# A change to a kernel

A Trainium2 kernel in Tile. Each change is traced through the code before it is run; then its result is given, and at the end why.

## The inputs

From the reference program:

~~~python
D_MODEL = 1024
BATCH = 1
SEQ = 512
DEPTH = 1
HEAD_DIM = 64
N_HEADS_A = 8
N_HEADS_B = 8
WIDTH_A = N_HEADS_A * HEAD_DIM
WIDTH_B = N_HEADS_B * HEAD_DIM
ROPE_DIM = HEAD_DIM // 4
ROPE_THETA = 500000.0
IDX_HEADS = 8
IDX_DIM = 64
TOPK_MAX = 256
BLOCK_Q = 128
D_FF = 4 * D_MODEL
EPS = 1e-6
IN_SPLITS = (WIDTH_A, WIDTH_A, WIDTH_A,
             WIDTH_B, WIDTH_B, WIDTH_B,
             IDX_HEADS * IDX_DIM, IDX_DIM,
             IDX_HEADS,
             D_MODEL, D_MODEL)
IN_COLS = sum(IN_SPLITS)
kernel_name = "hybrid_dsa_stickbreaking_sqrelu_block"
_drawn_inputs = setup_inputs
def setup_inputs(seed: int = 0) -> dict:
    key = jax.random.key(seed)
    ks = jax.random.split(key, 16)
    f32 = jnp.float32
    nrm = lambda k, shape, fan_in: jax.random.normal(k, shape, f32) * (fan_in ** -0.5)
    gain = lambda k: 1.0 + 0.05 * jax.random.normal(k, (DEPTH, D_MODEL), f32)
    return {
        "x": jax.random.normal(ks[0], (BATCH, SEQ, D_MODEL), f32),
        "c": jax.random.normal(ks[1], (BATCH, D_MODEL), f32),
        "w_ada": nrm(ks[2], (DEPTH, D_MODEL, 6 * D_MODEL), D_MODEL),
        "b_ada": 0.01 * jax.random.normal(ks[3], (DEPTH, 6 * D_MODEL), f32),
        "g_pre_mix": gain(ks[4]),
        "w_in": nrm(ks[5], (DEPTH, D_MODEL, IN_COLS), D_MODEL),
        "w_up_a": nrm(ks[6], (DEPTH, WIDTH_A, D_MODEL), WIDTH_A),
        "w_up_b": nrm(ks[7], (DEPTH, WIDTH_B, D_MODEL), WIDTH_B),
        "w_out": nrm(ks[8], (DEPTH, D_MODEL, D_MODEL), D_MODEL),
        "g_post_mix": gain(ks[9]),
        "g_pre_ffn": gain(ks[10]),
        "w_ff1": nrm(ks[11], (DEPTH, D_MODEL, D_FF), D_MODEL),
        "w_ff2": nrm(ks[12], (DEPTH, D_FF, D_MODEL), D_FF),
        "g_post_ffn": gain(ks[13]),
    }
def setup_inputs(seed=0):
    import zlib
    import numpy as np
    out = dict(_drawn_inputs(seed))
    spreads = {}
    factors = {'b_ada': 2.92}
    for name, (base, spread) in spreads.items():
        noise = np.random.default_rng([zlib.crc32(name.encode()), seed]).standard_normal(out[name].shape)
        drawn = base * np.exp(spread * noise) if base else spread * noise
        out[name] = __import__('jax').numpy.asarray(drawn.astype(out[name].dtype))
    for name, factor in factors.items():
        out[name] = (out[name] * factor).astype(out[name].dtype)
    return out
~~~

## The kernel

This version passes the check below.

~~~python
from contextlib import ExitStack
import concourse.bass as bass
import concourse.tile as tile
from concourse import mybir
from concourse.masks import make_identity
F32 = mybir.dt.float32
F32R = mybir.dt.float32r
BF16 = mybir.dt.bfloat16
AF = mybir.ActivationFunctionType
ALU = mybir.AluOpType
AX = mybir.AxisListType
P = 128
D = 1024
L = 512
NT = L // P
KT = D // P
HD = 64
NH = 8
FF = 4096
MF = FF // P
TOPK = 128
EPS = 1e-6
VA1 = 512 - HD - NH
VREST = (512 - VA1 + 512) // 2
V_CUTS = ((0, 3), (3, 6), (6, 8))
IDX_SCALE = (HD ** -0.5) * (NH ** -0.5)
QK_SCALE = HD ** -0.5
FILL = -3.0e38
SENT = -3.4e38
OFF = -1.0e30
ISC0 = (0, 0, 256, 640)
MSK0 = (0, 128, 384, 768)
PT_STRIDE = 384
PT_WORDS = 3 * PT_STRIDE + L
WBUF = 4
LAST = 4
EARLY = 4
EVAC = 3
ORDER = "bbggbggbaagggg"
AHEAD = 2
ROWS = 6
IDX_GAP = 1
TOP_GAP = (1, 1, 1)
LAG_A, LAG_B, V_LAG, QK_LAG = 3, 4, 2, 2
GAP_A = (1, 2, 2, 2)
GAP_B = (1, 2, 2, 2)
MANUAL = {mybir.EngineType.PE}
BANKS = {"mm": 2, "s": 3, "o": 1, "tr": 2}
WARM = (0, 0, 12, 50)
def layer_kernel(tc, x, ada, vecs, rope, w_first, w_v, w_b, w_a, w_gate, w_up, w_out, w_ff1, w_ff2, out):
    nc = tc.nc
    es = ExitStack()
    with es:
        per = es.enter_context(tc.tile_pool(name="per", bufs=1))
        psum = es.enter_context(tc.tile_pool(name="psum", bufs=2, space=bass.MemoryType.PSUM))
        cnt = [0]
        def uid(name):
            cnt[0] += 1
            return f"{name}_{cnt[0]}"
        csilu = per.tile([P, KT], F32, name="csilu")
        vec = per.tile([P, 88], F32, name="vec")
        nc.sync.dma_start(vec, vecs)
        ropet = per.tile([P, NT, 16], F32, name="ropet")
        nc.scalar.dma_start(ropet, rope)
        identr = per.tile([P, P], F32R, name="identr")
        identb = per.tile([P, P], BF16, name="identb")
        with tc.tile_pool(name="eye", bufs=1) as eye:
            ident0 = eye.tile([P, P], F32, name="ident0")
            make_identity(nc, ident0)
            nc.vector.tensor_copy(identr, ident0)
            nc.vector.tensor_copy(identb, ident0)
        ident = identr.bitcast(F32)
        strict = per.tile([P, P], BF16, name="strict")
        nc.gpsimd.memset(strict, 0.0)
        nc.gpsimd.affine_select(out=strict, in_=strict, pattern=[[-1, P]], compare_op=ALU.is_gt,
                                fill=OFF, base=0, channel_multiplier=1)
        zero = per.tile([P, 1], F32, name="zero")
        nc.gpsimd.memset(zero, 0.0)
        eps = per.tile([P, 1], F32, name="eps")
        nc.gpsimd.memset(eps, EPS)
        mod = per.tile([P, 48], F32, name="mod")
        g1 = per.tile([P, KT], F32, name="g1")
        g2 = per.tile([P, KT], F32, name="g2")
        ga = per.tile([P, 2 * KT], F32, name="ga")
        def stage(src, w=D):
            st = per.tile([P, D], F32, name=uid("st"), tag="st", bufs=3)
            nc.sync.dma_start(st[:, :w], src)
            return st
        def split(dst_hi, dst_lo, src):
            nc.scalar.activation(dst_hi, src, AF.Copy)
            nc.vector.tensor_tensor(dst_lo, src, dst_hi.bitcast(F32), op=ALU.subtract)
        wmore = []
        turn, wturn = [0], [0]
        def wload(src, w=D):
            st = stage(src, w)
            pool, tag, nb = per, "", WBUF
            if wmore:
                wturn[0] = (wturn[0] + 1) % (WBUF + 1)
                if wturn[0] == 0:
                    pool, tag, nb = wmore[0], "x", 1
            hi = pool.tile([P, D], F32R, name=uid("whi"), tag="whi" + tag, bufs=nb)
            lo = pool.tile([P, D], F32R, name=uid("wlo"), tag="wlo" + tag, bufs=nb)
            split(hi[:, :w], lo[:, :w], st[:, :w])
            return hi, lo
        def scaled_gain(dst, j, g0):
            nc.vector.scalar_tensor_tensor(dst, mod[:, j:j + 1], 1.0, vec[:, g0:g0 + 1], op0=ALU.add, op1=ALU.mult)
        def gated_gain(i, j, g0):
            nc.vector.tensor_tensor(ga[:, i:i + 1], mod[:, j:j + 1], vec[:, g0:g0 + 1], op=ALU.mult)
        def bank(tag, dt=F32):
            return psum.tile([P, 512], dt, name=uid(tag), tag=tag, bufs=BANKS[tag])
        def mm(o, lhsT, rhs, start, stop):
            nc.tensor.matmul(o, lhsT, rhs, start=start, stop=stop)
        def mm3(o, s_hi, s_lo, m_hi, m_lo, first, last):
            mm(o, s_hi, m_hi, first, False)
            mm(o, s_hi, m_lo, False, False)
            mm(o, s_lo, m_hi, False, last)
        cb = []
        def rows_of(dst, cols, copy):
            for i in range(2):
                ps = bank("tr")
                for j in range(4):
                    k = 4 * i + j
                    nc.tensor.transpose(ps[:, j * P:(j + 1) * P], cols[:, k:k + 1].to_broadcast([P, P]), ident)
                copy(dst[:, i * 512:(i + 1) * 512], ps)
        def small(w=1):
            return per.tile([P, w], F32, name=uid("sm"), tag=f"small{w}", bufs=12 if w == 1 else 4)
        def rstd_of(parts):
            r = parts[0]
            if len(parts) == 2:
                r = small()
                nc.vector.tensor_tensor(r, parts[0], parts[1], op=ALU.add)
            nc.scalar.activation(r, r, AF.Sqrt, scale=1.0 / D, bias=eps)
            nc.vector.reciprocal(r, r)
            return r
        flip = [0]
        def evac(dst, src):
            flip[0] += 1
            if flip[0] % EVAC:
                nc.scalar.activation(dst, src, AF.Copy)
            else:
                nc.vector.tensor_copy(dst, src)
        h_es = ExitStack()
        hpool = h_es.enter_context(tc.tile_pool(name="hT", bufs=1))
        hTh = [hpool.tile([P, L], F32R, name=f"hTh{k}") for k in range(KT)]
        hTl = [hpool.tile([P, L], F32R, name=f"hTl{k}") for k in range(KT)]
        u_es = ExitStack()
        up = u_es.enter_context(tc.tile_pool(name="u8", bufs=1))
        def slot(name, dt=F32, a=4):
            t = up.tile([P, 2048], dt, name=uid(name), tag="u8", bufs=6)
            return t.rearrange("p (a b) -> p a b", a=a)
        def half_slot(name, dt=F32):
            return up.tile([P, 1024], dt, name=uid(name), tag="u4", bufs=4)
        s_es = ExitStack()
        sp = s_es.enter_context(tc.tile_pool(name="start", bufs=1, side="right"))
        def first_ada(j):
            st = sp.tile([P, D], F32, name=uid("sa"), tag="sa", bufs=6)
            nc.sync.dma_start(st, ada[j])
            return st
        def ada_dot(j, st):
            nc.vector.tensor_tensor_reduce(out=st, in0=st, in1=cb[0], scale=1.0, scalar=vec[:, j:j + 1],
                                           op0=ALU.mult, op1=ALU.add, accum_out=mod[:, j:j + 1])
        def ada_cols(j):
            ada_dot(j, stage(ada[j]))
        xs = [slot(f"xs{i}", a=2) for i in range(2)]
        xv = x.rearrange("(t p) d -> t p d", p=P)
        for t in range(NT):
            nc.sync.dma_start(xs[t // 2][:, t % 2, :], xv[t])
        m_es = ExitStack()
        m_es.enter_context(tc.manual_schedule(engines={mybir.EngineType.DVE, mybir.EngineType.Activation, mybir.EngineType.PE}))
        ccol = vec[:, 80:88]
        nc.scalar.activation(csilu, ccol, AF.Sigmoid)
        nc.vector.tensor_tensor(csilu, csilu, ccol, op=ALU.mult)
        warm = small()
        nc.scalar.activation(warm, csilu[:, 0:1], AF.Sqrt, scale=0.0, bias=eps)
        cb.append(sp.tile([P, D], F32, name="cb"))
        rows_of(cb[0], csilu, nc.vector.tensor_copy)
        junk = sp.tile([P, D], BF16, name="junk")
        for t in range(NT):
            xt = xs[t // 2][:, t % 2, :]
            ss = small()
            nc.scalar.activation(junk, xt, AF.Square, accum_out=ss)
            r = rstd_of([ss])
            nc.vector.tensor_scalar(xt, xt, r, None, op0=ALU.mult)
        qi = slot("qi")
        acc_q = [None, bank("mm"), bank("mm"), bank("s")]
        acc_k = [bank("s"), bank("s"), bank("o"), bank("tr")]
        wfirst = {}
        def prepare(k):
            sc, sh = first_ada(8 + k), first_ada(k)
            st = stage(w_first[k])
            ada_dot(8 + k, sc)
            ada_dot(k, sh)
            scaled_gain(g1[:, k:k + 1], 8 + k, 48 + k)
            pt = bank("tr")
            for t in range(NT):
                nc.tensor.transpose(pt[:, t * P:(t + 1) * P], xs[t // 2][:, t % 2, k * P:(k + 1) * P], ident)
                for _ in range(WARM[t] if k == 0 else 0):
                    mm(acc_k[3][:, :P], identb, identb, True, True)
            hi = per.tile([P, D], F32R, name=uid("whi"), tag="whi", bufs=WBUF)
            lo = per.tile([P, D], F32R, name=uid("wlo"), tag="wlo", bufs=WBUF)
            split(hi, lo, st)
            hf = sp.tile([P, L], F32, name=uid("hf"), tag="hf", bufs=2)
            nc.scalar.activation(hf, pt, AF.Identity, scale=g1[:, k:k + 1], bias=mod[:, k:k + 1])
            split(hTh[k], hTl[k], hf)
            wfirst[k] = hi, lo
        prepare(0)
        for k in range(KT):
            if k + 1 < KT:
                prepare(k + 1)
            hi, lo = wfirst[k]
            for acc, cs in ((acc_q, slice(0, 512)), (acc_k, slice(512, D))):
                for t in range(NT):
                    if acc[t] is not None:
                        ts = slice(t * P, (t + 1) * P)
                        mm3(acc[t], hTh[k][:, ts], hTl[k][:, ts], hi[:, cs], lo[:, cs], k == 0, k == KT - 1)
        m_es.close()
        isc = slot("isc", a=1)[:, 0]
        kw = isc[:, 1152:1152 + NT * (HD + NH)].rearrange("p (t d) -> p t d", t=NT)
        for t in range(1, NT):
            nc.scalar.activation(qi[:, t - 1], acc_q[t], AF.Copy)
        va = slot("va")
        def first_out(t, ps):
            nc.vector.tensor_copy(kw[:, t, :HD], ps[:, :HD])
            nc.vector.tensor_scalar(kw[:, t, HD:], ps[:, HD:HD + NH], IDX_SCALE, None, op0=ALU.mult)
            nc.scalar.activation(va[:, t, :VA1], ps[:, HD + NH:], AF.Copy)
        for t in range(NT):
            first_out(t, acc_k[t])
        s_es.close()
        t_es = ExitStack()
        tp = t_es.enter_context(tc.tile_pool(name="tmp", bufs=1, side="right"))
        def row(name, dt=F32):
            return tp.tile([P, 512], dt, name=uid(name), tag="row", bufs=ROWS)
        def pt_tile(e):
            return tp.tile([P, PT_WORDS], F32, name=uid("pT"), tag=f"pT{e}")
        def do_rope(v, nh, t0=0):
            nt = NT - t0
            co = ropet[:, t0:, None, 0:8].to_broadcast([P, nt, nh, 8])
            si = ropet[:, t0:, None, 8:16].to_broadcast([P, nt, nh, 8])
            n = nt * nh * 8
            v1, v2 = v[:, :, :, 0:8], v[:, :, :, 8:16]
            ra, rb = row("ra"), row("rb")
            a, b, d, e = (r[:, i * 256:i * 256 + n].rearrange("p (t h d) -> p t h d", t=nt, h=nh)
                          for r in (ra, rb) for i in range(2))
            nc.vector.tensor_tensor(a, v1, co, op=ALU.mult)
            nc.vector.tensor_tensor(b, v2, si, op=ALU.mult)
            nc.vector.tensor_tensor(d, v2, co, op=ALU.mult)
            nc.vector.tensor_tensor(e, v1, si, op=ALU.mult)
            nc.vector.tensor_tensor(v1, a, b, op=ALU.subtract)
            nc.vector.tensor_tensor(v2, d, e, op=ALU.add)
        def q_parts(src):
            s = tp.tile([P, NT, 2, HD], F32R, name=uid("qs"), tag="qs")
            nt = src.shape[1]
            split(s[:, NT - nt:, 0, :], s[:, NT - nt:, 1, :], src)
            return s
        def k_parts(src):
            s = tp.tile([P, NT, 3, HD], F32R, name=uid("ks"), tag="ks")
            split(s[:, :, 0, :], s[:, :, 1, :], src)
            nc.scalar.activation(s[:, :, 2, :], s[:, :, 0, :].bitcast(F32), AF.Copy)
            return s
        def q_pair():
            return tp.tile([P, 2, L], F32R, name=uid("qT"), tag="qT", bufs=2)
        def k_pair():
            return tp.tile([P, 4, L], F32R, name=uid("kT"), tag="kT", bufs=2)
        def turned(dst, s, i, t0=0):
            ps = bank("tr", F32R)
            for t in range(t0, NT):
                nc.tensor.transpose(ps[:, t * P:(t + 1) * P], s[:, t, i:i + 2].rearrange("p a d -> p (a d)"), identr)
            evac(dst[:, t0 * P:], ps[:, t0 * P:].bitcast(F32))
        def scores(q, kk, b, more=False):
            n = max(256, (b + 1) * P)
            ps = bank("s")
            mm(ps[:, :n], q[:, b * P:(b + 1) * P], kk[:, 0, :n], True, False)
            mm(ps[:, :n], q[:, b * P:(b + 1) * P], kk[:, 1, :n], False, not more)
            return ps
        mask = tp.tile([P, 1280], BF16, name="mask")
        nc.gpsimd.memset(mask[:, :P], 0.0)
        nc.gpsimd.affine_select(out=mask[:, :P], in_=mask[:, :P], pattern=[[-1, P]], compare_op=ALU.is_ge,
                                fill=OFF, base=0, channel_multiplier=1)
        tasks = []
        now = [0]
        tens = {}
        def spawn(gen, delay=0):
            tasks.append([now[0] + delay, gen])
        def tick():
            now[0] += 1
            for task in list(tasks):
                if task[0] <= now[0]:
                    try:
                        task[0] = now[0] + next(task[1])
                    except StopIteration:
                        tasks.remove(task)
        def indexer():
            do_rope(kw[:, :, None, :HD], 1)
            s = k_parts(kw[:, :, :HD])
            do_rope(qi[:, :NT - 1].rearrange("p t (h d) -> p t h d", h=NH), NH, 1)
            yield 2
            kk = tp.tile([P, 2, L], F32R, name="kTi")
            for i in range(2):
                turned(kk[:, i], s, i)
            head = lambda h: q_parts(qi[:, :NT - 1, h * HD:(h + 1) * HD])
            s = head(0)
            yield 2
            prev = None
            for h in range(NH + 1):
                q = None
                if h < NH:
                    q = tp.tile([P, L], F32R, name=uid("qTi"), tag="qTi", bufs=2)
                    turned(q, s, 0, 1)
                    if h + 1 < NH:
                        s = head(h + 1)
                    yield 1
                if prev is not None:
                    for b in range(1, NT):
                        n = (b + 1) * P
                        ps = scores(prev, kk, b)
                        r = row("rel")
                        nc.scalar.activation(r[:, :n], ps[:, :n], AF.Relu)
                        dst = isc[:, ISC0[b]:ISC0[b] + n]
                        w = kw[:, b, HD + h - 1:HD + h]
                        if h == 1:
                            nc.vector.tensor_scalar(dst, r[:, :n], w, None, op0=ALU.mult)
                        else:
                            nc.vector.scalar_tensor_tensor(dst, r[:, :n], w, dst, op0=ALU.mult, op1=ALU.add)
                    yield IDX_GAP
                prev = q
            for b in range(1, NT):
                dg = isc[:, ISC0[b] + b * P:ISC0[b] + (b + 1) * P]
                nc.gpsimd.affine_select(out=dg, in_=dg, pattern=[[-1, P]], compare_op=ALU.is_ge,
                                        fill=FILL, base=0, channel_multiplier=1)
            for i in range(TOPK // 8):
                for b in range(1, NT):
                    cur = isc[:, ISC0[b]:ISC0[b] + (b + 1) * P]
                    m8 = small(8)
                    nc.vector.max(out=m8, in_=cur)
                    nc.vector.match_replace(out=cur, in_to_replace=m8, in_values=cur, imm_value=SENT)
                    yield TOP_GAP[b - 1]
            for b in range(1, NT):
                n = (b + 1) * P
                nc.vector.tensor_scalar(mask[:, MSK0[b]:MSK0[b] + n], isc[:, ISC0[b]:ISC0[b] + n],
                                        -3.3e38, OFF, op0=ALU.is_gt, op1=ALU.mult)
            tens["mask"] = True
        def unit(hp, b, qk, v_src, rows, pT, lag, close):
            n = (b + 1) * P
            ps = [rows(qk[e][0], qk[e][1], b) for e in range(2)]
            yield lag
            while hp and f"v{rows.__name__}{hp - 1}" not in tens:
                yield 1
            for e in range(2):
                tr = bank("tr")
                for j in range(b + 1):
                    nc.tensor.transpose(tr[:, j * P:(j + 1) * P], ps[e][:, j * P:(j + 1) * P], ident)
                src = tr[:, :n].rearrange("p (j q) -> p j q", q=P)
                if b * P + (b + 1) * PT_STRIDE <= PT_WORDS:
                    dst = pT[e][:, b * P:b * P + (b + 1) * PT_STRIDE].rearrange("p (j q) -> p j q", q=PT_STRIDE)
                    evac(dst[:, :, :P], src)
                else:
                    dst = pT[e][:, b * P:b * P + b * PT_STRIDE].rearrange("p (j q) -> p j q", q=PT_STRIDE)
                    evac(dst[:, :, :P], src[:, :b])
                    evac(pT[e][:, b * P + b * PT_STRIDE:b * P + b * PT_STRIDE + P], src[:, b])
            if b < NT - 1:
                return
            yield V_LAG
            o = bank("o")
            for j in range(NT):
                for e in range(2):
                    h = 2 * hp + e
                    mm(o[e * HD:(e + 1) * HD, j * P:], v_src[:, j, h * HD:(h + 1) * HD],
                       pT[e][:, j * PT_STRIDE + j * P:j * PT_STRIDE + L], j == 0, j == NT - 1)
            close(hp, o)
            tens[f"v{rows.__name__}{hp}"] = True
        def attend(key, v_src, rows, lag, gap, close):
            for hp in range(NH // 2):
                while f"{key}{hp}" not in tens:
                    yield 1
                yield QK_LAG
                pT = [pt_tile(e) for e in range(2)]
                for b in range(NT):
                    spawn(unit(hp, b, tens[f"{key}{hp}"], v_src, rows, pT, lag, close))
                    yield gap[b]
        def rows_a(q, kk, b):
            n = (b + 1) * P
            ps = scores(q, kk, b)
            nm, sm = small(), small()
            p = row("p")
            nc.vector.tensor_tensor_reduce(out=p[:, :n], in0=ps[:, :n], in1=mask[:, MSK0[b]:MSK0[b] + n], scale=-1.0,
                                           scalar=3.0e38, op0=ALU.add, op1=ALU.min, accum_out=nm)
            nc.scalar.activation(p[:, :n], p[:, :n], AF.Exp, scale=-1.0, bias=nm, accum_out=sm)
            nc.vector.reciprocal(sm, sm)
            nc.vector.tensor_scalar(p[:, :n], p[:, :n], sm, None, op0=ALU.mult)
            return p
        def rows_b(q, kk, b):
            n = (b + 1) * P
            ps = scores(q, kk, b, True)
            mm(ps[:, b * P:n], identb, strict, False, True)
            a, be = row("a"), row("be")
            nc.scalar.activation(a[:, :n], ps[:, :n], AF.Sigmoid, scale=-1.0)
            nc.scalar.activation(be[:, :n], ps[:, :n], AF.Sigmoid)
            nc.vector.tensor_tensor_scan(a[:, n - 1::-1], a[:, n - 1::-1], zero.to_broadcast([P, n]), 1.0,
                                         op0=ALU.mult, op1=ALU.add)
            nc.vector.tensor_tensor(be[:, :n - 1], be[:, :n - 1], a[:, 1:n], op=ALU.mult)
            return be
        srcs = [(w_v[g, i, :, :(k1 - k0) * VREST], (k1 - k0) * VREST) for g in range(2) for i, (k0, k1) in enumerate(V_CUTS)]
        feeds = {"b": iter(w_b[i] for i in range(8)), "g": iter(w_gate[i] for i in range(8)), "a": iter(w_a[i] for i in range(8))}
        for kind in ORDER:
            srcs += [(next(feeds[kind]), D) for _ in range({"b": 2, "g": 1, "a": 4}[kind])]
        for m in range(KT):
            srcs += [(w_gate[KT + m], D), (w_up[m], D)]
        ready = []
        def wnext(i=[0]):
            while len(ready) < min(len(srcs), i[0] + 1 + AHEAD):
                ready.append(wload(*srcs[len(ready)]))
            i[0] += 1
            return ready[i[0] - 1]
        def cols_T(w):
            hi, lo = w
            ps = bank("mm")
            for k in range(KT):
                cs = slice(k * P, (k + 1) * P)
                mm3(ps, hi[:, cs], lo[:, cs], hTh[k], hTl[k], k == 0, k == KT - 1)
                if k % 2 and k < KT - 1:
                    yield
            return ps
        def pair_b(hp):
            qq = q_pair()
            kk = k_pair()
            ps = yield from cols_T(wnext())
            for e in range(2):
                r, o = slice(e * HD, (e + 1) * HD), slice((1 - e) * HD, (2 - e) * HD)
                nc.scalar.activation(qq[r, e], ps[r], AF.Copy, scale=QK_SCALE)
                nc.vector.scalar_tensor_tensor(qq[o, e], ps[r], QK_SCALE, qq[r, e].bitcast(F32), op0=ALU.mult, op1=ALU.subtract)
            yield
            ps = yield from cols_T(wnext())
            for e in range(2):
                r, o = slice(e * HD, (e + 1) * HD), slice((1 - e) * HD, (2 - e) * HD)
                nc.scalar.activation(kk[r, 2 * e], ps[r], AF.Copy)
                nc.scalar.activation(kk[o, 2 * e + 1], ps[r], AF.Copy)
                nc.vector.tensor_tensor(kk[r, 2 * e + 1], ps[r], kk[r, 2 * e].bitcast(F32), op=ALU.subtract)
                evac(kk[o, 2 * e], kk[r, 2 * e + 1].bitcast(F32))
            yield
            tens[f"b{hp}"] = [(qq[:, e], kk[:, 2 * e:2 * e + 2]) for e in range(2)]
        def project(dst, scale):
            ws = [wnext(), wnext()]
            for t in range(NT):
                ts = slice(t * P, (t + 1) * P)
                ps = bank("mm")
                for k in range(KT):
                    hi, lo = ws[k // 4]
                    cs = slice((k % 4) * 256, (k % 4 + 1) * 256)
                    mm3(ps[:, :256], hTh[k][:, ts], hTl[k][:, ts], hi[:, cs], lo[:, cs], k == 0, k == KT - 1)
                    if k == 3:
                        yield
                nc.scalar.activation(dst[:, t], ps[:, :256], AF.Copy, scale=scale)
                if t == NT - 1:
                    do_rope(dst.rearrange("p t (h d) -> p t h d", h=4), 4)
                yield
        def project_v(g, outs):
            ws = [wnext() for _ in V_CUTS]
            for t in range(NT):
                ts = slice(t * P, (t + 1) * P)
                ps = bank("mm")
                for i, (k0, k1) in enumerate(V_CUTS):
                    hi, lo = ws[i]
                    for k in range(k0, k1):
                        cs = slice((k - k0) * VREST, (k - k0 + 1) * VREST)
                        mm3(ps[:, :VREST], hTh[k][:, ts], hTl[k][:, ts], hi[:, cs], lo[:, cs], k == 0, k == KT - 1)
                        if k == 3:
                            yield
                for dst, d0, s0, w in outs:
                    nc.scalar.activation(dst[:, t, d0:d0 + w], ps[:, s0:s0 + w], AF.Copy)
                yield
        def prep_a(g):
            qa, ka = tens[f"p{g}"]
            for hp in (2 * g, 2 * g + 1):
                while hp > 1 and f"vrows_a{hp - 2}" not in tens:
                    yield 1
                q, kk = q_pair(), k_pair()
                for e in range(2):
                    cs = slice((hp % 2) * P + e * HD, (hp % 2) * P + (e + 1) * HD)
                    qs, ks = q_parts(qa[:, :, cs]), k_parts(ka[:, :, cs])
                    yield 2
                    turned(q[:, e], qs, 0)
                    for i in range(2):
                        turned(kk[:, 2 * e + i], ks, i)
                    yield 1
                while "mask" not in tens or "vrows_b3" not in tens:
                    yield 1
                tens[f"a{hp}"] = [(q[:, e], kk[:, 2 * e:2 * e + 2]) for e in range(2)]
        def main_stream():
            vb = tens["vb"]
            r = 512 - VA1
            yield from project_v(0, ((va, VA1, 0, r), (vb, 0, r, VREST - r)))
            yield from project_v(1, ((vb, VREST - r, 0, VREST),))
            nb = ng = na = 0
            for kind in ORDER:
                if kind == "b":
                    yield from pair_b(nb)
                    nb += 1
                elif kind == "g":
                    ps = yield from cols_T(wnext())
                    nc.scalar.activation(tens["sga"][ng // 4][:, ng % 4], ps, AF.Copy)
                    ng += 1
                    yield
                else:
                    qa = half_slot("qa").rearrange("p (t d) -> p t d", t=NT)
                    ka = half_slot("ka").rearrange("p (t d) -> p t d", t=NT)
                    yield from project(qa, QK_SCALE)
                    yield from project(ka, 1.0)
                    tens[f"p{na}"] = (qa, ka)
                    spawn(prep_a(na))
                    na += 1
        def close_b(hp, o):
            if "ob" not in tens:
                tens["ob"] = slot("ob")
            nc.scalar.activation(tens["ob"][:, hp], o, AF.Copy)
        def close_a(hp, o):
            if "oah" not in tens:
                tens["oah"], tens["oal"] = slot("oah", F32R), slot("oal", F32R)
            split(tens["oah"][:, hp], tens["oal"][:, hp], o)
        tens["vb"] = slot("vb")
        tens["sga"] = [slot("sga") for _ in range(2)]
        order_es = ExitStack()
        order_es.enter_context(tc.manual_schedule(engines=MANUAL))
        spawn(indexer())
        spawn(attend("b", tens["vb"], rows_b, LAG_B, GAP_B, close_b))
        spawn(attend("a", va, rows_a, LAG_A, GAP_A, close_a))
        for _ in main_stream():
            tick()
        while tasks:
            tick()
        order_es.close()
        t_es.close()
        m_es = ExitStack()
        mp = m_es.enter_context(tc.tile_pool(name="merged", bufs=1, side="right"))
        mgh = [mp.tile([P, L], F32R, name=f"mgh{m}") for m in range(KT)]
        mgl = [mp.tile([P, L], F32R, name=f"mgl{m}") for m in range(KT)]
        obh = [half_slot("obh", F32R).rearrange("p (a b) -> p a b", a=2) for _ in range(2)]
        obl = [half_slot("obl", F32R).rearrange("p (a b) -> p a b", a=2) for _ in range(2)]
        obh, obl = ([t[:, i] for t in o for i in range(2)] for o in (obh, obl))
        for i in range(4):
            split(obh[i], obl[i], tens["ob"][:, i])
        oah, oal = ([tens[n][:, i] for i in range(4)] for n in ("oah", "oal"))
        cb[0] = mp.tile([P, D], F32, name="cb2")
        rows_of(cb[0], csilu, evac)
        def drain(gen):
            while True:
                try:
                    next(gen)
                except StopIteration as e:
                    return e.value
        gsl = slot("mrg")
        for m in range(KT):
            pg = drain(cols_T(wnext()))
            sgb, ta = gsl[:, 2 * (m % 2)], gsl[:, 2 * (m % 2) + 1]
            nc.scalar.activation(sgb, pg, AF.Sigmoid)
            hi, lo = wnext()
            pa, pb = bank("s"), bank("s")
            for ps, oh, ol, c0 in ((pb, obh, obl, 512), (pa, oah, oal, 0)):
                for k in range(4):
                    cs = slice(c0 + k * P, c0 + (k + 1) * P)
                    mm3(ps, hi[:, cs], lo[:, cs], oh[k], ol[k], k == 0, k == 3)
            nc.vector.tensor_tensor(sgb, pb, sgb, op=ALU.mult)
            sga = tens["sga"][m // 4][:, m % 4]
            nc.scalar.activation(sga, sga, AF.Sigmoid)
            nc.vector.tensor_tensor(ta, pa, tens["sga"][m // 4][:, m % 4], op=ALU.mult)
            nc.vector.tensor_tensor(sgb, sgb, ta, op=ALU.add)
            split(mgh[m], mgl[m], sgb)
            ada_cols(32 + m)
            scaled_gain(g2[:, m:m + 1], 32 + m, 64 + m)
            ada_cols(24 + m)
            ada_cols(16 + m)
            gated_gain(m, 16 + m, 56 + m)
        u_es.close()
        h_es.close()
        def residual(pool, ys, xt, gb, done_half):
            jk = pool.tile([P, 512], BF16, name=uid("jk"), tag="jk")
            yg = pool.tile([P, D], F32, name=uid("yg"), tag="yg", bufs=2)
            parts = []
            for n in range(2):
                cs = slice(n * 512, (n + 1) * 512)
                ss = small()
                nc.scalar.activation(jk, ys[n], AF.Square, accum_out=ss)
                nc.vector.tensor_tensor(yg[:, cs], ys[n], gb[:, cs], op=ALU.mult)
                parts.append(ss)
            r = rstd_of(parts)
            for n in range(2):
                cs = slice(n * 512, (n + 1) * 512)
                nc.vector.scalar_tensor_tensor(xt[:, cs], yg[:, cs], r, xt[:, cs], op0=ALU.mult, op1=ALU.add)
                done_half(n, cs)
        x1p = es.enter_context(tc.tile_pool(name="x1p", bufs=1))
        x1 = [x1p.tile([P, D], F32, name=f"x1_{t}") for t in range(NT)]
        for t in range(NT):
            nc.gpsimd.dma_start(x1[t], xv[t])
        wmore.append(x1p)
        h2_es = ExitStack()
        h2p = h2_es.enter_context(tc.tile_pool(name="h2p", bufs=1))
        h2h = h2p.tile([P, KT, L], F32R, name="h2h")
        h2l = h2p.tile([P, KT, L], F32R, name="h2l")
        w_es = ExitStack()
        wp = w_es.enter_context(tc.tile_pool(name="wres", bufs=1))
        ga1b = wp.tile([P, D], F32, name="ga1b")
        rows_of(ga1b, ga[:, :KT], evac)
        wo = []
        for k in range(KT):
            if k < WBUF:
                wo.append(wload(w_out[k]))
            else:
                st = stage(w_out[k])
                hi = wp.tile([P, D], F32R, name=f"woh{k}")
                lo = wp.tile([P, D], F32R, name=f"wol{k}")
                split(hi, lo, st)
                wo.append((hi, lo))
        for t in range(NT):
            ts = slice(t * P, (t + 1) * P)
            tag = ("mm", "s")[t % 2]
            ys = [bank(tag), bank(tag)]
            for n in range(2):
                cs = slice(n * 512, (n + 1) * 512)
                for k in range(KT):
                    hi, lo = wo[k]
                    mm3(ys[n], mgh[k][:, ts], mgl[k][:, ts], hi[:, cs], lo[:, cs], k == 0, k == KT - 1)
            sq = []
            def half_sq(n, cs):
                jk = wp.tile([P, 512], BF16, name=uid("jk"), tag="jk")
                ss = small()
                nc.scalar.activation(jk, x1[t][:, cs], AF.Square, accum_out=ss)
                sq.append(ss)
            residual(wp, ys, x1[t], ga1b, half_sq)
            r = rstd_of(sq)
            xn = wp.tile([P, D], F32, name=uid("xn"), tag="yg", bufs=2)
            for n in range(2):
                nc.vector.tensor_scalar(xn[:, n * 512:(n + 1) * 512], x1[t][:, n * 512:(n + 1) * 512], r, None, op0=ALU.mult)
                pt = bank("tr")
                for i in range(4):
                    k = 4 * n + i
                    nc.tensor.transpose(pt[:, i * P:(i + 1) * P], xn[:, k * P:(k + 1) * P], ident)
                hf = wp.tile([P, 4, P], F32, name=uid("h2f"), tag="h2f", bufs=2)
                ks = slice(4 * n, 4 * n + 4)
                nc.vector.tensor_tensor(hf, pt.rearrange("p (a b) -> p a b", a=4),
                                        g2[:, ks].unsqueeze(2).to_broadcast([P, 4, P]), op=ALU.mult)
                nc.vector.tensor_tensor(hf, hf, mod[:, 24 + 4 * n:28 + 4 * n].unsqueeze(2).to_broadcast([P, 4, P]), op=ALU.add)
                split(h2h[:, ks, ts], h2l[:, ks, ts], hf)
        w_es.close()
        m_es.close()
        u2p = es.enter_context(tc.tile_pool(name="u2p", bufs=1, side="right"))
        u2 = [u2p.tile([P, L], F32, name=f"u2_{m}") for m in range(MF)]
        f2p = es.enter_context(tc.tile_pool(name="f2p", bufs=1, side="right"))
        ga2b = f2p.tile([P, D], F32, name="ga2b")
        cb[0] = f2p.tile([P, D], F32, name="cb3")
        rows_of(cb[0], csilu, evac)
        def ff1(m, w, t0, t1):
            hi, lo = w
            turn[0] += 1
            ps = bank(("mm", "s", "o", "mm", "s", "s")[turn[0] % 6])
            cs = slice(t0 * P, t1 * P)
            for k in range(KT):
                ws = slice(k * P, (k + 1) * P)
                mm3(ps[:, cs], hi[:, ws], lo[:, ws], h2h[:, k, cs], h2l[:, k, cs], k == 0, k == KT - 1)
            nc.scalar.activation(u2[m][:, cs], ps[:, cs], AF.Relu)
            nc.vector.tensor_tensor(u2[m][:, cs], u2[m][:, cs], u2[m][:, cs], op=ALU.mult)
        ws = [wload(w_ff1[m]) for m in range(EARLY)]
        for h in range(2):
            for m in range(EARLY):
                ff1(m, ws[m], 2 * h, 2 * h + 2)
        for m in range(EARLY, MF):
            ff1(m, wload(w_ff1[m]), 0, NT)
            if m % 2 and m >= MF - 2 * KT:
                i = (m - MF + 2 * KT) // 2
                ada_cols(40 + i)
                gated_gain(KT + i, 40 + i, 72 + i)
        rows_of(ga2b, ga[:, KT:], evac)
        accs = [[bank(a), bank(b)] for a, b in (("tr", "tr"), ("mm", "mm"), ("s", "s"), ("s", "o"))]
        def ff2(t, k, uw, ns):
            (uh, ul), (hi, lo) = uw
            ts = slice(t * P, (t + 1) * P)
            f, l = k == 0, k == MF - 1
            for s, w, first, last in ((uh, hi, f, False), (uh, lo, False, False), (ul, hi, False, l)):
                for n in ns:
                    mm(accs[t][n], s[:, ts], w[:, n * 512:(n + 1) * 512], first, last)
        def operands(k):
            w = wload(w_ff2[k])
            uh = f2p.tile([P, L], F32R, name=uid("uh"), tag="uh", bufs=5)
            ul = f2p.tile([P, L], F32R, name=uid("ul"), tag="ul", bufs=5)
            split(uh, ul, u2[k])
            return (uh, ul), w
        for k in range(MF - LAST):
            uw = operands(k)
            for t in range(NT):
                ff2(t, k, uw, (0, 1))
        uws = [operands(k) for k in range(MF - LAST, MF)]
        ov = out.rearrange("(t p) d -> t p d", p=P)
        for t in range(NT):
            for n in range(2):
                for i in range(LAST):
                    ff2(t, MF - LAST + i, uws[i], (n,))
            def store(n, cs):
                (nc.sync, nc.scalar)[n].dma_start(ov[t][:, cs], x1[t][:, cs])
            residual(f2p, accs[t], x1[t], ga2b, store)
        h2_es.close()
_OUT = ((L, D), "float32")
def _tiles(w, cols=P):
    import numpy as np
    k, n = w.shape
    return np.ascontiguousarray(
        w.reshape(k // P, P, n // cols, cols).transpose(2, 1, 0, 3).reshape(n // cols, P, (k // P) * cols))
def _quads(w):
    import numpy as np
    return np.ascontiguousarray(w.reshape(2, 4, P, 256).transpose(0, 2, 1, 3).reshape(2, P, D))
def _layout(inputs):
    import numpy as np
    a = {k: np.asarray(v) for k, v in inputs.items()}
    w_in = a["w_in"][0]
    cut = np.cumsum([0, 512, 512, 512, 512, 512, 512, 512, 64, 8, 1024, 1024])
    qa, ka, va, qb, kb, vb, qi, ki, wi, gta, gtb = (w_in[:, cut[i]:cut[i + 1]] for i in range(11))
    first = np.concatenate([qi, ki, wi, va[:, :VA1]], axis=1).reshape(KT, P, D)
    rest = np.concatenate([va[:, VA1:], vb], axis=1).reshape(KT, P, 2, VREST)
    w_v = np.zeros((2, 3, P, 3 * VREST), np.float32)
    for g in range(2):
        for i, (k0, k1) in enumerate(V_CUTS):
            w_v[g, i, :, :(k1 - k0) * VREST] = rest[k0:k1, :, g].transpose(1, 0, 2).reshape(P, (k1 - k0) * VREST)
    cols = lambda v: v.reshape(-1, P).T
    vecs = np.concatenate([cols(a["b_ada"][0]), cols(a["g_pre_mix"][0]), cols(a["g_post_mix"][0]),
                           cols(a["g_pre_ffn"][0]), cols(a["g_post_ffn"][0]),
                           cols(a["c"][0])], axis=1)
    pos = np.arange(L, dtype=np.float32)
    inv = (np.float32(500000.0) ** (-np.arange(0, 16, 2, dtype=np.float32) / np.float32(16))).astype(np.float32)
    ang = pos[:, None] * inv[None, :]
    rope = np.concatenate([np.cos(ang), np.sin(ang)], axis=1).reshape(NT, P, 16).transpose(1, 0, 2)
    arrays = {
        "x": a["x"][0],
        "ada": a["w_ada"][0].T.reshape(48, P, D),
        "vecs": vecs,
        "rope": rope,
        "w_first": first,
        "w_v": w_v,
        "w_b": np.stack([_tiles(qb), _tiles(kb)], axis=1).reshape(8, P, D),
        "w_a": np.concatenate([_quads(w[:, g * 256:(g + 1) * 256]) for g in range(2) for w in (qa, ka)], axis=0),
        "w_gate": np.concatenate([_tiles(gta), _tiles(gtb)], axis=0),
        "w_up": np.concatenate([_tiles(a["w_up_a"][0]), _tiles(a["w_up_b"][0])], axis=2),
        "w_out": a["w_out"][0].reshape(KT, P, D),
        "w_ff1": _tiles(a["w_ff1"][0]),
        "w_ff2": a["w_ff2"][0].reshape(MF, P, D),
    }
    return {k: np.ascontiguousarray(v) for k, v in arrays.items()}
def kernel(**inputs):
    import numpy as np
    import concourse.bacc as bacc
    from concourse.bass_utils import run_bass_kernel_spmd
    arrays = _layout(inputs)
    nc = bacc.Bacc("TRN2", target_bir_lowering=False, num_devices=1)
    feeds, args = {}, []
    for name, v in arrays.items():
        feeds[f"in_{name}_dram"] = v
        args.append(nc.dram_tensor(f"in_{name}_dram", v.shape, mybir.dt.from_np(v.dtype), kind="ExternalInput").ap())
    args.append(nc.dram_tensor("out_0_dram", _OUT[0], mybir.dt.from_np(np.dtype(_OUT[1])), kind="ExternalOutput").ap())
    with tile.TileContext(nc) as tc:
        layer_kernel(tc, *args)
    r = run_bass_kernel_spmd(nc, [feeds], core_ids=[0])
    return r.results[0]["out_0_dram"].reshape(1, L, D)
~~~

## The check

Each version is built for the chip and then run in the instruction-level simulator with its race detector on. The run must end, and the outputs must be finite and agree with the reference within bounds. A version can fail by a data race, a semaphore race, a deadlock, NaN or inf, wrong values, a read of memory that it has not written, or a refusal by the build. The simulator fills memory that was never written with NaN and refuses most reads of bytes that still belong to an earlier tile. Tile gives a tile its slot at its first write; tiles of one tag take their slots in the order in which the code first writes them, while other ready work may be reordered; a deadlock over slots is found when the kernel is built.

## Change 1, to the kernel above

~~~diff
--- before.py
+++ after.py
@@ -35,15 +35,15 @@
 WBUF = 4
 LAST = 4
 EARLY = 4
-EVAC = 3
-ORDER = "bbggbggbaagggg"
-AHEAD = 2
-ROWS = 6
-IDX_GAP = 1
+EVAC = 4
+ORDER = "bbgbbaagggggg"
+AHEAD = 1
+ROWS = 5
+IDX_GAP = 2
 TOP_GAP = (1, 1, 1)
-LAG_A, LAG_B, V_LAG, QK_LAG = 3, 4, 2, 2
-GAP_A = (1, 2, 2, 2)
-GAP_B = (1, 2, 2, 2)
+LAG_A, LAG_B, V_LAG, QK_LAG = 3, 3, 4, 2
+GAP_A = (2, 2, 2, 2)
+GAP_B = (2, 2, 2, 2)
 MANUAL = {mybir.EngineType.PE}
 BANKS = {"mm": 2, "s": 3, "o": 1, "tr": 2}
 WARM = (0, 0, 12, 50)
@@ -405,6 +405,7 @@
             srcs += [(next(feeds[kind]), D) for _ in range({"b": 2, "g": 1, "a": 4}[kind])]
         for m in range(KT):
             srcs += [(w_gate[KT + m], D), (w_up[m], D)]
+        srcs += [(w_out[k], D) for k in range(WBUF)]
         ready = []
         def wnext(i=[0]):
             while len(ready) < min(len(srcs), i[0] + 1 + AHEAD):
@@ -602,7 +603,7 @@
         wo = []
         for k in range(KT):
             if k < WBUF:
-                wo.append(wload(w_out[k]))
+                wo.append(wnext())
             else:
                 st = stage(w_out[k])
                 hi = wp.tile([P, D], F32R, name=f"woh{k}")
~~~

### Trace

1. The diff, in order.
 - `EVAC` 3→4: picks which of ScalarE and VectorE evacuates "tr" banks.
 - `ORDER` becomes `"bbgbbaagggggg"`: order and number of "b", "g", "a" jobs; touches `srcs`, `sga`, tags whi/wlo, u8, u4, qT, kT.
 - `AHEAD` 2→1: weight prefetch depth.
 - `ROWS` 6→5: slots of tag "row".
 - `IDX_GAP` 1→2, `LAG_B` 4→3, `V_LAG` 2→4, `GAP_A[0]` and `GAP_B[0]` 1→2: places of PE instructions in the manual order.
 - `srcs += [(w_out[k], D) for k in range(WBUF)]` and `wo.append(wnext())`: four w_out tiles go through the prefetch list.

2. `EVAC`. `evac` uses `activation` Copy or `tensor_copy`, both from PSUM to SBUF with the same operands. Either engine may read PSUM and write SBUF, so legality holds whichever is picked. Tile orders the accesses.

3. Row slots. Can five rows starve PE, whose order is fixed? For one pair of B heads, spawn at tick T gives U0 scores at T+1, U1 at T+3, U2 at T+5, U3 at T+7. Transposes fall `LAG_B`=3 later: T+4, T+6, T+8, T+10. So when U1's rows are written, U0 holds two `be`. U1 writes a0, be0 (4 held), a1 (5), and be1 takes a0's slot after the multiply by `a[:, 1:n]`. Five suffice, and U0's transposes at T+4 precede U2's scores at T+5. `rows_a` needs only one row per head, so it peaks at four.

4. Rope rows. `do_rope` in `project` asks for `ra` and `rb` while up to four `p` may be held. `rb` then waits for a transpose. The next tick holds those transposes, whose rows already have slots; the `project` matmuls on PE in between need only "mm" banks and weights. No cycle. Indexer `rel` rows are freed by VectorE alone, so one free row serves them one by one.

5. `V_LAG`=4. U3 transposes at T+10, V products at T+14, where `tens[f"v..."]` is set. The next pair spawns at T+10 at the earliest; its U0 scores come at T+11, transposes due at T+14, after U3 in the task list. `while hp and f"v..." not in tens` keeps pT (one slot per head) from being rewritten before the V matmuls. U2' scores come at T+15, so again only two units hold rows.

6. qT/kT, two slots each. `project_v` takes 16 yields, b0 17-24, b1 25-32, g 33-36, b2 37-44, b3 45-52. `tens["b0"]` is set at step 25, so hp0 scores fall at ticks 28, 30, 32, 34. b2's first write of qT is at step 40, after tick 34. hp1 scores are at 38 to 44; b3's first write is at step 48. hp2 scores end at 54 and hp3 at 64; `prep_a(0)` starts at tick 69. Every reuse on PE follows the last reader.

7. Weight slots. `project_v` holds 3 tiles plus 1 ahead, four in all, with `WBUF`=4. `project` holds 2 plus 1. In the merge loop the last `wnext()` for w_up also fetches w_out[0], before `wmore.append(x1p)`. The calls for `wo` fetch w_out[1], [2], [3]: four live, in four slots. `min(len(srcs), ...)` stops the last fetch.

8. `wturn` shift. Three w_out loads now follow `wmore.append` where four did. w_ff1[0] therefore takes a "whi" slot (turn 4), waiting on w_out[0]'s last matmul, and w_ff1[1] takes the "x" slot (turn 0). Any four consecutive loads use at most one "x" and at most four "whi". The `LAST`=4 tiles held at the end fit. No cycle there.

9. Does the index of `wnext` still meet the right source? `srcs` is built from the same `ORDER` string, so consumer and list agree: 6 for V, 2 per "b", 1 per "g", 4 per "a", then 16 for the merge, then 4. The w_out calls line up whatever the number of "g".

10. But is the number of "g" still right? Spell the string in threes: `bbg` `bba` `agg` `ggg` `g`: 13 letters. "b" is 4, "a" is 2, "g" is 1+2+3+1 = 7. The old string `bbg` `gbg` `gba` `agg` `gg` has 14 letters with "g" = 1+2+1+2+2 = 8. The constant needed is `KT` = 8: the merge reads `tens["sga"][m // 4][:, m % 4]` for m = 0..7.

11. Writers of `sga` before the merge: only `nc.scalar.activation(tens["sga"][ng // 4][:, ng % 4], ps, AF.Copy)`, with ng from 0. First trip ng=0 writes `sga[0][:, 0]`; middle ng=4 writes `sga[1][:, 0]`; last ng=6 writes `sga[1][:, 2]`. Columns `sga[1][:, 3]`, 512 fp32 per partition, have no writer before the merge. `feeds["g"]` is simply not exhausted (w_gate[7] never loads), so nothing raises at that point.

12. Reader: at m = 7, `nc.scalar.activation(sga, sga, AF.Sigmoid)` reads `sga[1][:, 3]`, then `tensor_tensor(ta, pa, ...)`. Is it covered by an earlier memset? None exists. Tag "u8" has 6 slots, and xs0, xs1, qi, isc, va, vb use them first, so sga[1] sits in a slot that an earlier tile filled. Its first write is ng=4; the last quarter still carries the earlier tile's bytes. The simulator refuses such a read.

13. Slot count in "u8": sga[0] at step 36, `ob` around tick 41, sga[1] around step 100, `oah` and `oal` after the mask. At that stage va, sga[0] and `ob` are live, and the slots of isc, vb and one of qi or xs are free: enough for three. No deadlock precedes the read.

14. Weighing. The retimed schedule and the w_out prefetch trace clean. The shortened `ORDER` leaves one quarter of `sga[1]` unwritten, and the m = 7 Sigmoid reads it on every schedule. Were the read allowed, wrong values would follow, but the read itself comes first. The forecast is a refused read of bytes this tile never wrote.

Verdict before the run: it reads memory that it has not written, or goes out of bounds (chance of passing: 21 in 100).

### Result

The version read memory that it had not written, or went out of bounds.

~~~text
RuntimeError: Attempt to read data for sbuf tensor sga_78_606 (id: 98) accessed memory that's uninitialized
~~~

## Trying a fix

Steps 10 to 12 found this fault. The tensor `sga_78_606` fits `sga[1]`, whose column 3 the merge reads at m = 7 although the seven "g" of the new `ORDER` never write it. The repair must supply an eighth "g"; at the end, it moves no other job.

~~~diff
--- before.py
+++ after.py
@@ -37,5 +37,5 @@
 EARLY = 4
 EVAC = 4
-ORDER = "bbgbbaagggggg"
+ORDER = "bbgbbaaggggggg"
 AHEAD = 1
 ROWS = 5
~~~

With four "b", two "a" and eight "g", ng reaches 7, so `sga[1][:, 3]` gets its writer and w_gate[7] loads; `srcs` grows with the same string. The added job holds one weight tile plus one ahead, within `WBUF`, and adds no tile to "u8". What remains at risk is a fault hidden behind the first, in the retimed schedule with five rows or in the w_out prefetch. Both recount clean, so a pass is likely. Chance of passing: 86 in 100.

The patched version passed the check.

The run confirms that the eighth "g" is all that the checked kernel lacked; the patched version was not run on a chip. The patch cures the fault, adds no other order and gives up nothing of the change: one "g" still stands before the "a" jobs where the kernel before the change had four, and the new gaps, `ROWS = 5` and the w_out prefetch stay. The place of the added letter was not compared with others.

## Why change 1 failed

The rule comes from the code: `ORDER` must hold `KT` = 8 "g", since each "g" makes one write of `sga` and the merge reads eight blocks. The kernel before the change was protected by `"bbggbggbaagggg"`, which has 8.

A chip would be harmed too (not run): by the code, output channels 896 to 1023 of the A gate would come from whatever the slot held, because `w_gate[7]` is never projected.

The trace in hindsight. Two steps say too much, and neither changes the forecast. Step 2 calls every `evac` a copy from PSUM to SBUF (step 1 likewise speaks only of "tr" banks), but `evac(kk[o, 2 * e], kk[r, 2 * e + 1].bitcast(F32))` copies SBUF to SBUF; either engine may do that as well. Step 12 says that the last quarter of the slot still carries an earlier tile's bytes. The code does not settle that: `qi` is written only in its first three quarters and `isc` only up to column 1440, so if the slot came from one of them those bytes may never have been written. In either case `sga[1]` never wrote them.

Step 10 decided the case; steps 11 and 12 carried it to the read at m = 7. Recounted and right: 16 yields of `project_v`, hp0 scores at ticks 28 to 34, the `qT` rewrite at step 40, and `w_ff1[1]` on the "x" slot.

The failing run shows that the build found no slot deadlock, but tests nothing past the merge. The patched version keeps five rows, PE in manual order, `AHEAD = 1`, the new gaps and the `w_out` prefetch, and it ran to the end with outputs within bounds. That bears out the verdicts of steps 3 to 9 in the simulator, though it does not test their tick counts one by one.

To carry over. When a change rewrites a schedule string that also sets how many times a writer runs, count each letter and compare it with the range the later loop reads, here "g" against `KT`. A source list built from the same string stays consistent and will not expose a missing letter.
